# Start of the first layer: the decay constant and the memory sum of squares move to GpSimd, the memory-key products take other PSUM banks with a later norm broadcast, and the first input loads go on the scalar DMA queue

A Trainium2 kernel in Tile, reviewed for correctness before it was run.

## The reference

~~~python
import jax, jax.numpy as jnp
from jax import lax
import numpy as np
D_MODEL = 1024
BATCH = 1
SEQ = 1024
DEPTH = 2
N_A_LAYERS = DEPTH // 2
N_B_LAYERS = DEPTH - N_A_LAYERS
HEAD_DIM = 64
MIX_WIDTH = D_MODEL
MEM_HEADS = 4
MEM_WIDTH = MEM_HEADS * HEAD_DIM
N_MEM = 256
LRU_WIDTH = MIX_WIDTH - MEM_WIDTH
LRU_BLOCKS = 6
LRU_BLOCK = LRU_WIDTH // LRU_BLOCKS
CONV_WIDTH = 4
LRU_C = 8.0
SWA_Q_HEADS = (MIX_WIDTH - MEM_WIDTH) // HEAD_DIM
SWA_KV_HEADS = 4
SWA_GROUP = SWA_Q_HEADS // SWA_KV_HEADS
KV_WIDTH = SWA_KV_HEADS * HEAD_DIM
WINDOW = 128
BLOCK = 128
ROPE_DIM = HEAD_DIM // 4
ROPE_THETA = 500000.0
D_FF = -(-8 * D_MODEL // (3 * 256)) * 256
A_IN_WIDTH = 2 * LRU_WIDTH + MEM_WIDTH
B_IN_WIDTH = SWA_Q_HEADS * HEAD_DIM + MEM_WIDTH
EPS = 1e-6
NEG_INF = -1e30
kernel_name = "hybrid_rglru_swa_sink_yoco"
def rms_norm(x, g):
    xf = x.astype(jnp.float32)
    y = xf * lax.rsqrt(jnp.mean(xf * xf, axis=-1, keepdims=True) + EPS)
    return (y * g.astype(jnp.float32)).astype(x.dtype)
def rope_tables(seq):
    inv_freq = 1.0 / (ROPE_THETA ** (jnp.arange(0, ROPE_DIM, 2, dtype=jnp.float32) / ROPE_DIM))
    ang = jnp.arange(seq, dtype=jnp.float32)[:, None] * inv_freq[None, :]
    return jnp.cos(ang), jnp.sin(ang)
def apply_partial_rope(x, cos, sin):
    half = ROPE_DIM // 2
    xr = x[..., :ROPE_DIM].astype(jnp.float32)
    x1, x2 = xr[..., :half], xr[..., half:]
    c = cos[None, :, None, :]
    s = sin[None, :, None, :]
    rot = jnp.concatenate([x1 * c - x2 * s, x2 * c + x1 * s], axis=-1).astype(x.dtype)
    return jnp.concatenate([rot, x[..., ROPE_DIM:]], axis=-1)
def causal_depthwise_conv(x, w, b):
    c = x.shape[-1]
    y = lax.conv_general_dilated(
        x, w[:, None, :].astype(x.dtype), window_strides=(1,),
        padding=[(CONV_WIDTH - 1, 0)], dimension_numbers=("NWC", "WIO", "NWC"),
        feature_group_count=c)
    return y + b
def _linear_recurrence_combine(left, right):
    a1, b1 = left
    a2, b2 = right
    return a1 * a2, a2 * b1 + b2
def rg_lru(x, w_r, b_r, w_i, b_i, lam):
    bsz, seq, width = x.shape
    xb = x.reshape(bsz, seq, LRU_BLOCKS, LRU_BLOCK)
    r = jax.nn.sigmoid(jnp.einsum("bshi,hij->bshj", xb, w_r)
                       + b_r.reshape(LRU_BLOCKS, LRU_BLOCK)).reshape(bsz, seq, width)
    i = jax.nn.sigmoid(jnp.einsum("bshi,hij->bshj", xb, w_i)
                       + b_i.reshape(LRU_BLOCKS, LRU_BLOCK)).reshape(bsz, seq, width)
    log_a = LRU_C * r.astype(jnp.float32) * jax.nn.log_sigmoid(lam.astype(jnp.float32))
    a = jnp.exp(log_a)
    mult = jnp.sqrt(jnp.maximum(1.0 - jnp.exp(2.0 * log_a), 0.0))
    first = (jnp.arange(seq) == 0)[None, :, None]
    mult = jnp.where(first, 1.0, mult)
    u = mult * (i * x).astype(jnp.float32)
    _, h = lax.associative_scan(_linear_recurrence_combine, (a, u), axis=1)
    return h.astype(x.dtype)
def sliding_window_attention_with_sinks(q, k, v, sinks):
    bsz, seq = q.shape[0], q.shape[1]
    nb = seq // BLOCK
    qb = q.reshape(bsz, nb, BLOCK, SWA_KV_HEADS, SWA_GROUP, HEAD_DIM)
    def band(t):
        cur = t.reshape(bsz, nb, BLOCK, SWA_KV_HEADS, HEAD_DIM)
        prev = jnp.concatenate([jnp.zeros_like(cur[:, :1]), cur[:, :-1]], axis=1)
        return jnp.concatenate([prev, cur], axis=2)
    kb, vb = band(k), band(v)
    scores = jnp.einsum("bnqkgd,bnckd->bnkgqc", qb, kb).astype(jnp.float32) * (HEAD_DIM ** -0.5)
    qi = jnp.arange(BLOCK)[:, None] + BLOCK
    ci = jnp.arange(2 * BLOCK)[None, :]
    rel = qi - ci
    in_window = (rel >= 0) & (rel < WINDOW)
    has_prev = (jnp.arange(nb) > 0)[:, None, None] | (ci >= BLOCK)[None]
    mask = in_window[None] & has_prev
    scores = jnp.where(mask[None, :, None, None], scores, NEG_INF)
    sink = sinks.astype(jnp.float32).reshape(1, 1, SWA_KV_HEADS, SWA_GROUP, 1, 1)
    m = jnp.maximum(jnp.max(scores, axis=-1, keepdims=True), sink)
    e = jnp.exp(scores - m)
    probs = e / (jnp.sum(e, axis=-1, keepdims=True) + jnp.exp(sink - m))
    out = jnp.einsum("bnkgqc,bnckd->bnqkgd", probs.astype(v.dtype), vb)
    return out.reshape(bsz, seq, SWA_Q_HEADS * HEAD_DIM)
def memory_attention(q, mk, mv):
    bsz, seq = q.shape[0], q.shape[1]
    s = jnp.einsum("bshd,bmhd->bhsm", q, mk).astype(jnp.float32) * (HEAD_DIM ** -0.5)
    p = jax.nn.softmax(s, axis=-1).astype(mv.dtype)
    o = jnp.einsum("bhsm,bmhd->bshd", p, mv)
    return o.reshape(bsz, seq, MEM_WIDTH)
def swiglu_ffn(x, w_in, w_out):
    gu = x @ w_in
    g, u = gu[..., :D_FF], gu[..., D_FF:]
    return (jax.nn.silu(g) * u) @ w_out
def setup_inputs(seed: int = 0) -> dict:
    key = jax.random.key(seed)
    ks = jax.random.split(key, 24)
    def nrm(k, shape, scale):
        return jax.random.normal(k, shape, dtype=jnp.float32) * scale
    def gain(k, shape):
        return 1.0 + 0.05 * jax.random.normal(k, shape, dtype=jnp.float32)
    u = jax.random.uniform(ks[14], (N_A_LAYERS, LRU_WIDTH), dtype=jnp.float32,
                           minval=0.81, maxval=0.998)
    a0 = jnp.sqrt(u)
    lru_lambda = jnp.log(a0) - jnp.log1p(-a0)
    return {
        "x": nrm(ks[0], (BATCH, SEQ, D_MODEL), 1.0),
        "mem": nrm(ks[1], (BATCH, N_MEM, D_MODEL), 1.0),
        "norm_mix_pre": gain(ks[2], (DEPTH, D_MODEL)),
        "norm_mix_post": gain(ks[3], (DEPTH, D_MODEL)),
        "norm_ffn_pre": gain(ks[4], (DEPTH, D_MODEL)),
        "norm_ffn_post": gain(ks[5], (DEPTH, D_MODEL)),
        "mem_norm": gain(ks[6], (D_MODEL,)),
        "w_mem_kv": nrm(ks[7], (DEPTH, D_MODEL, 2 * MEM_WIDTH), D_MODEL ** -0.5),
        "w_in_a": nrm(ks[8], (N_A_LAYERS, D_MODEL, A_IN_WIDTH), D_MODEL ** -0.5),
        "conv_w": nrm(ks[9], (N_A_LAYERS, CONV_WIDTH, LRU_WIDTH), CONV_WIDTH ** -0.5),
        "conv_b": nrm(ks[10], (N_A_LAYERS, LRU_WIDTH), 0.02),
        "w_gate_r": nrm(ks[11], (N_A_LAYERS, LRU_BLOCKS, LRU_BLOCK, LRU_BLOCK), LRU_BLOCK ** -0.5),
        "b_gate_r": nrm(ks[12], (N_A_LAYERS, LRU_WIDTH), 0.02),
        "w_gate_i": nrm(ks[13], (N_A_LAYERS, LRU_BLOCKS, LRU_BLOCK, LRU_BLOCK), LRU_BLOCK ** -0.5),
        "b_gate_i": nrm(ks[15], (N_A_LAYERS, LRU_WIDTH), 0.02),
        "lru_lambda": lru_lambda,
        "norm_kv": gain(ks[16], (D_MODEL,)),
        "w_kv_shared": nrm(ks[17], (D_MODEL, 2 * KV_WIDTH), D_MODEL ** -0.5),
        "w_in_b": nrm(ks[18], (N_B_LAYERS, D_MODEL, B_IN_WIDTH), D_MODEL ** -0.5),
        "sinks": nrm(ks[19], (N_B_LAYERS, SWA_Q_HEADS), 1.0),
        "w_out": nrm(ks[20], (DEPTH, MIX_WIDTH, D_MODEL), MIX_WIDTH ** -0.5),
        "w_ffn_in": nrm(ks[21], (DEPTH, D_MODEL, 2 * D_FF), D_MODEL ** -0.5),
        "w_ffn_out": nrm(ks[22], (DEPTH, D_FF, D_MODEL), D_FF ** -0.5),
    }
def reference(x, mem, norm_mix_pre, norm_mix_post, norm_ffn_pre, norm_ffn_post, mem_norm,
              w_mem_kv, w_in_a, conv_w, conv_b, w_gate_r, b_gate_r, w_gate_i, b_gate_i,
              lru_lambda, norm_kv, w_kv_shared, w_in_b, sinks, w_out, w_ffn_in, w_ffn_out):
    bsz, seq = x.shape[0], x.shape[1]
    n_mem = mem.shape[1]
    cos, sin = rope_tables(seq)
    mem_n = rms_norm(mem, mem_norm)
    h = x
    shared_k = None
    shared_v = None
    for l in range(DEPTH):
        hn = rms_norm(h, norm_mix_pre[l])
        mkv = mem_n @ w_mem_kv[l]
        mk = mkv[..., :MEM_WIDTH].reshape(bsz, n_mem, MEM_HEADS, HEAD_DIM)
        mv = mkv[..., MEM_WIDTH:].reshape(bsz, n_mem, MEM_HEADS, HEAD_DIM)
        if l < N_A_LAYERS:
            a = l
            proj = hn @ w_in_a[a]
            xr = proj[..., :LRU_WIDTH]
            gate = proj[..., LRU_WIDTH:2 * LRU_WIDTH]
            mq = proj[..., 2 * LRU_WIDTH:].reshape(bsz, seq, MEM_HEADS, HEAD_DIM)
            xr = causal_depthwise_conv(xr, conv_w[a], conv_b[a])
            y = rg_lru(xr, w_gate_r[a], b_gate_r[a], w_gate_i[a], b_gate_i[a], lru_lambda[a])
            y = y * jax.nn.gelu(gate)
        else:
            b = l - N_A_LAYERS
            proj = hn @ w_in_b[b]
            q = proj[..., :SWA_Q_HEADS * HEAD_DIM].reshape(bsz, seq, SWA_Q_HEADS, HEAD_DIM)
            mq = proj[..., SWA_Q_HEADS * HEAD_DIM:].reshape(bsz, seq, MEM_HEADS, HEAD_DIM)
            q = apply_partial_rope(q, cos, sin)
            y = sliding_window_attention_with_sinks(q, shared_k, shared_v, sinks[b])
        m_out = memory_attention(mq, mk, mv)
        mixed = jnp.concatenate([y, m_out], axis=-1) @ w_out[l]
        h = h + rms_norm(mixed, norm_mix_post[l])
        f = swiglu_ffn(rms_norm(h, norm_ffn_pre[l]), w_ffn_in[l], w_ffn_out[l])
        h = h + rms_norm(f, norm_ffn_post[l])
        if l == N_A_LAYERS - 1:
            kv = rms_norm(h, norm_kv) @ w_kv_shared
            shared_k = apply_partial_rope(
                kv[..., :KV_WIDTH].reshape(bsz, seq, SWA_KV_HEADS, HEAD_DIM), cos, sin)
            shared_v = kv[..., KV_WIDTH:].reshape(bsz, seq, SWA_KV_HEADS, HEAD_DIM)
    return h
_drawn_inputs = setup_inputs
def setup_inputs(seed=0):
    import zlib
    import numpy as np
    out = dict(_drawn_inputs(seed))
    spreads = {}
    factors = {'mem_norm': 2.816, 'b_gate_r': 8.0, 'b_gate_i': 7.689, 'sinks': 18.023, 'norm_kv': 7.444}
    for name, (base, spread) in spreads.items():
        noise = np.random.default_rng([zlib.crc32(name.encode()), seed]).standard_normal(out[name].shape)
        drawn = base * np.exp(spread * noise) if base else spread * noise
        out[name] = __import__('jax').numpy.asarray(drawn.astype(out[name].dtype))
    for name, factor in factors.items():
        out[name] = (out[name] * factor).astype(out[name].dtype)
    return out
~~~

## The kernel before

This version passed the check below.

Parts that the change does not touch are left out, as marked.

~~~python
from contextlib import ExitStack
import concourse.bass as bass
import concourse.tile as tile
from concourse import mybir
from concourse.masks import make_identity
F32 = mybir.dt.float32
F32R = mybir.dt.float32r
AF = mybir.ActivationFunctionType
ALU = mybir.AluOpType
AX = mybir.AxisListType
P = 128
D = 1024
T = 1024
H = 512
KT = D // P
NM = 256
FF = 2816
NFB = FF // P
NL = 6
EPS = 1e-6
NEG = -8e30
G_MEM, G_MIX_PRE, G_MIX_POST, G_FFN_PRE, G_FFN_POST, G_KV = 0, 8, 24, 40, 56, 72
C_CONV, C_CONVB, C_BR, C_BI, C_LAM, C_SINK = 80, 104, 110, 116, 122, 128
NC_COLS = 140
KSPLIT = 4
PLACED = 48
GATE_PLACE, WARM, MEM_LATE, UNITS_A = 80, 11, 2, ((0, 1, 0), (2, 0, 0))
A_PLACES, F_PLACES, END_PLACES = (72, 84), (10, 20, 108, 118), (30, 48)
PACED_FROM, PACED = 5, 22
W0_PLACE, IN_PLACES = 36, [120 + 10 * k for k in range(8)]
LATE_ORDER = [0, 1, 2, 3, 6, 7, 4, 5]
SPARE = [[("qs", "qs"), ("pb", "pb")], [("pb", "pb"), ("ph", "ph")]]
MIX_TAIL, OUT_LAG, MIX_PLACES = 2, 27, (10, 20, 108, 118)
QUOTA, MEM_UNITS = ([0] * 8 + [1] * 4, [1] * 6 + [2] * 6), (2, 5, 8, 12)
WEIGHT_LEAD, EVICT_LEAD, NORM_LEAD = 1000, 300, 300
NEXT_WEIGHTS = ([("wb", NL), ("wb", NL + 1), ("wk", 0), ("wk", 1), ("wv", 0), ("wv", 1)] +
                [("wb", j) for j in range(NL)] + [("wo", m) for m in range(KT)])
OPEN_LEAD = 150
KEYS = "kf", "pb"
POST_STEPS = range(4, 20, 2)
LATE_PRODUCTS, LAST_STEPS = (2, 5, 3), range(36, 132, 12)
OUT_PARTS = {1: (0, 0), 2: (1, 0), 3: (1, 0), 4: (1, 1), 5: (1, 1), 6: (0, 0), 7: (0, 1)}
NO_SYNC = mybir.DependencyInfo(mybir.DependencyClass.NoSync, mybir.DependencyReason.DATA)
SHUF = list(range(8, 16)) + list(range(0, 8)) + list(range(16, 32))
class Trunk:
    def __init__(self, ctx, tc, a):
        self.tc, self.nc, self.a = tc, tc.nc, a
        self.n = 0
        pool = lambda name, **kw: ctx.enter_context(tc.tile_pool(name=name, **kw))
        self.cp = pool("consts", bufs=1)
        self.ap = pool("act", bufs=16)
        self.fp = pool("acc", bufs=16)
        self.sp = pool("stat", bufs=1)
        self.dp = pool("dram", bufs=1, space=bass.MemoryType.DRAM)
        self.stack = None
        self.marks, self.mms, self.parted = [], [], {}
    def phase(self, name, psum, *pools):
        if self.stack is not None:
            self.stack.close()
        self.stack = ExitStack()
        self.pend, self.outs, self.chain, self.where = [], [], None, {}
        pool = lambda nme, **kw: self.stack.enter_context(
            self.tc.tile_pool(name=f"{nme}_{name}", bufs=1, reuse_waits="tile", **kw))
        for i, tags in enumerate(pools):
            p = pool(f"p{i}")
            self.where.update({tag: (p, n) for tag, n in tags.items()})
        self.ps = {k: (pool(k, space=bass.MemoryType.PSUM), n) for k, n in psum.items()}
    def tile(self, pool, bufs, tag, shape, dt):
        self.n += 1
        return pool.tile(list(shape), dt, tag=tag, bufs=bufs, name=f"{tag}_{self.n}")
    def psum(self, tag, shape=(P, H)):
        return self.tile(*self.ps[tag], tag, shape, F32)
    def t(self, tag, shape=(P, H), dt=F32):
        pool, n = self.where[tag] if tag in self.where else self.where["rest"]
        return self.tile(pool, n, tag, shape, dt)
    def acc_tile(self):
        return self.tile(self.fp, 16, "acc", (P, H), F32)
    def act_tile(self):
        return self.tile(self.ap, 16, "ah", (P, H), F32R), self.tile(self.ap, 16, "al", (P, H), F32R)
# ... lines 80 to 82 left out
    def table(self, *args, **kw):
        ins = self.nc.scalar.activation(*args, **kw)
        if self.chain is not None:
            self.tc.add_manual_dep(ins.ins, self.chain.ins.name, NO_SYNC, reason="activation table order")
# ... lines 87 to 89 left out
    def load(self, src, tag="ld", shape=(P, H)):
        w = src.shape[-1]
        x = self.t(tag, shape)
        self.nc.sync.dma_start(x[:, :w], src)
        return x[:, :w]
    def attend(self, unit=None):
        if unit is not None:
            self.pend.append(unit())
        while len(self.pend) > (unit is not None):
            self.outs.append(self.pend.pop(0)())
    def weight(self, src, gain=None, k=KT, tags=("wh", "wl"), eng=None):
        with self.tc.high_priority(offset=WEIGHT_LEAD):
            return self.load_weight(src, gain, k, tags, eng)
    def load_weight(self, src, gain=None, k=KT, tags=("wh", "wl"), eng=None):
        nc = self.nc
        m = D // k
        raw = self.t("wraw", (P, k, m))
        nc.sync.dma_start(raw, src)
        if gain is not None:
            nc.gpsimd.tensor_tensor(raw, raw, self.cst[:, gain:gain + k].unsqueeze(2).broadcast_to([P, k, m]),
                                    op=ALU.mult)
        wh, wl = (self.t(tag, (P, k, m), F32R) for tag in tags)
        self.split(wh, wl, raw, eng)
        return wh, wl
    def first_weight(self, src, w=None):
        raw = self.t("wraw", (P, KT, P))
        if w is None:
            whole = [self.t(tag, (P, KT, P), F32R) for tag in ("wh", "wl")]
            w = [[x[:, 4 * i:4 * i + 4] for x in whole] for i in range(2)]
        def piece(k0, k1):
            self.nc.sync.dma_start(raw[:, k0:k1], src[:, k0:k1])
            self.split(*(x[:, k0 % 4:k1 - k0 + k0 % 4] for x in w[k0 // 4]), raw[:, k0:k1])
        return w, piece
    def spare(self, i):
        return [[self.quad(self.t(tag, dt=F32R)) for tag in tags] for tags in SPARE[i]]
    def warm(self):
        out = self.psum("oo")
        for _ in range(WARM):
            self.nc.tensor.matmul(out[:, :P], self.ident, self.ident, start=True, stop=True)
    def proj(self, w, act, n, out=None, ks=None):
        nc = self.nc
        if out is None:
            out = self.psum("mm")
        ks = range(KT) if ks is None else ks
        ks = list(ks)
        for i, k in enumerate(ks):
            ah, al = act[n][k]
            wh, wl = (x[:, k % 4] for x in w[k // 4]) if isinstance(w, list) else (x[:, k] for x in w)
            self.mms += [nc.tensor.matmul(out, wh, al, start=i == 0, stop=False),
                         nc.tensor.matmul(out, wh, ah, start=False, stop=False),
# ... lines 140 to 152 left out
    def split_store(self, key, i, raw):
        nc = self.nc
        gain, k = self.next_source(key)[1:]
        if gain is not None:
            g = gain + i * k // 2
            gains = self.cst[:, g:g + k // 2].unsqueeze(2).broadcast_to(list(raw.shape))
            self.after(nc.gpsimd.tensor_tensor(raw, raw, gains, op=ALU.mult), self.evicted)
        if i == 0:
            self.parted[key] = self.dp.tile([2, P, D], F32, name=f"parted_{key[0]}{key[1]}")
        flat = raw.rearrange("p k c -> p (k c)")
        halves = [self.tile(self.fp, 16, "acc", (P, H), F32R) for _ in range(2)]
        self.after(nc.scalar.copy(halves[0], flat), self.evicted)
        nc.vector.tensor_tensor(halves[1], flat, halves[0].bitcast(F32), op=ALU.subtract)
        for x, d in zip(halves, (0, 1)):
            nc.sync.dma_start(self.parted[key][d, :, i * H:i * H + H], x.bitcast(F32))
    def keep(self, key, w):
        self.parted[key] = self.dp.tile([2, P, D], F32, name=f"kept_{key[0]}{key[1]}")
        for x, d in zip(w, self.parted[key]):
            self.nc.sync.dma_start(d.rearrange("p (k c) -> p k c", k=x.shape[1]), x.bitcast(F32))
    def fetch(self, key, k=KT):
        with self.tc.high_priority(offset=WEIGHT_LEAD):
            w = [self.t(tag, (P, k, D // k), F32R) for tag in ("wh", "wl")]
            for x, d in zip(w, self.parted[key]):
                self.nc.sync.dma_start(x.bitcast(F32), d.rearrange("p (k c) -> p k c", k=k))
        return tuple(w)
    def fetch_quads(self, key, prev):
        w = []
        for i in range(2):
            w.append([self.quad(x) for x in self.act_tile()])
            for x, d in zip(w[i], self.parted[key]):
                self.after(self.nc.sync.dma_start(x.bitcast(F32), self.quad(d[:, i * H:i * H + H])), prev)
        return w
    def sumsq(self, s, src, first, w=H, tag="sq", eng=None):
        nc = self.nc
        if first:
            nc.scalar.activation(s, src, AF.Square)
        else:
            q = self.t(tag)
            nc.scalar.activation(q[:, :w], src, AF.Square)
            (eng or nc.vector).tensor_tensor(s, s, q[:, :w], op=ALU.add)
    def sums(self, tiles, who, tags=(), w=H):
        seen = set()
        def take(m, x, q=None):
            i = int(who[m])
            eng, s = tiles[i]
            if i not in seen:
                seen.add(i)
                return self.nc.scalar.activation(s, x, AF.Square)
            if q is None:
                q = self.t(tags[m % len(tags)])[:, :w]
            self.square = self.nc.scalar.activation(q, x, AF.Square)
            self.summed = eng.tensor_tensor(s, s, q, op=ALU.add)
        return take
    def rcol(self, s, tag, w=H):
        nc = self.nc
        nb = w // P
        st = self.psum("oo")
        s = s if isinstance(s, list) else [s]
        cells = [(j, x) for x in s for j in range(nb)]
        self.marks.append([nc.tensor.matmul(st[:, j:j + 1], x[:, j * P:(j + 1) * P], self.ones,
                                            start=i == 0, stop=i == len(cells) - 1)
                           for i, (j, x) in enumerate(cells)])
        rc = self.tile(self.cp, 1, f"rc{tag}", (P, nb), F32)
        self.mean = nc.vector.tensor_scalar(rc, st[:, :nb], 1.0 / D, EPS, op0=ALU.mult, op1=ALU.add)
        self.pow = nc.gpsimd.tensor_tensor(rc, rc, self.mhalf[:, :nb], op=ALU.pow)
        return rc
    def spread(self, rc, rs=None):
        nc = self.nc
        nb = rc.shape[-1]
        br = self.psum("oo")
        self.marks.append([nc.tensor.matmul(br[:, j * P:(j + 1) * P], rc[:, j:j + 1].broadcast_to([P, P]), self.ident,
                                            start=True, stop=True) for j in range(nb)])
        if rs is None:
            return br
        nc.scalar.copy(rs, br[:, :nb * P])
        return rs
    def rstd(self, s, tag, own=None, w=H, copy=True):
        with self.tc.high_priority(offset=NORM_LEAD):
            rc = self.rcol(s, tag, w)
            if not copy:
                return rc, self.spread(rc)
            rs = self.t(own, (P, w)) if own else self.tile(self.sp, 1, f"rs{tag}", (P, w), F32)
            return rc, self.spread(rc, rs)
    def constants(self):
        nc, cp = self.nc, self.cp
        self.ident = cp.tile([P, P], F32, name="ident")
        self.cst = cp.tile([P, NC_COLS], F32, name="cst")
        with self.tc.high_priority(offset=2 * WEIGHT_LEAD):
            nc.sync.dma_start(self.cst, self.a["cst"])
        make_identity(nc, self.ident)
        self.ones = cp.tile([P, 1], F32, name="ones")
        nc.gpsimd.memset(self.ones, 1.0)
        self.mhalf = cp.tile([P, 4], F32, name="mhalf")
        nc.gpsimd.memset(self.mhalf, -0.5)
    def lambda_const(self, prev):
        nc, cp = self.nc, self.cp
        lam = self.cst[:, C_LAM:C_LAM + NL]
        t = [self.t(f"lam{i}", (P, NL)) for i in range(5)]
        e, d, s, s2, h = t
        nc.scalar.activation(e, lam, AF.Abs)
        self.table(e, e, AF.Exp, scale=-1.0)
        self.after(nc.vector.tensor_scalar(d, e, 2.0, None, op0=ALU.add), prev)
        nc.vector.reciprocal(d, d)
        nc.vector.tensor_tensor(s, e, d, op=ALU.mult)
        nc.vector.tensor_tensor(s2, s, s, op=ALU.mult)
        self.after(nc.vector.memset(h, 1.0 / 19.0), prev)
        for q in (17, 15, 13, 11, 9, 7, 5, 3, 1):
            nc.vector.tensor_tensor(h, h, s2, op=ALU.mult)
            nc.vector.tensor_scalar(h, h, 1.0 / q, None, op0=ALU.add)
        nc.vector.tensor_tensor(h, h, s, op=ALU.mult)
        self.after(nc.vector.tensor_scalar(d, lam, 0.0, None, op0=ALU.min), prev)
        self.cl = cp.tile([P, NL], F32, name="cl")
        self.cl2 = cp.tile([P, NL], F32, name="cl2")
        nc.vector.scalar_tensor_tensor(self.cl, h, -2.0, d, op0=ALU.mult, op1=ALU.add)
        nc.vector.tensor_scalar(self.cl2, self.cl, 16.0, None, op0=ALU.mult)
        nc.vector.tensor_scalar(self.cl, self.cl, 8.0, None, op0=ALU.mult)
    def kdup_far(self, kf, r, kh, kl, prev):
        here = slice(r, r + 64)
        low = self.split(kh[here], kl[here], kf[here])
        self.after(self.cast, prev[0])
        self.after(low, prev[1])
        for x in (kh, kl):
            self.nc.sync.dma_start(x[64 - r:128 - r].bitcast(F32), x[here].bitcast(F32))
    def kdup(self, kf, r, kh, kl):
        nc = self.nc
        for o in (0, 64):
            nc.scalar.copy(kh[o:o + 64], kf[r:r + 64])
        for o in (0, 64):
            nc.vector.tensor_tensor(kl[o:o + 64], kf[r:r + 64], kh[r:r + 64].bitcast(F32), op=ALU.subtract)
    def qstack(self, qf, r, qs):
        nc = self.nc
        nc.scalar.copy(qs[r:r + 64], qf[r:r + 64])
        nc.vector.tensor_tensor(qs[64 - r:128 - r], qf[r:r + 64], qs[r:r + 64].bitcast(F32), op=ALU.subtract)
    def mem_kv(self, layer, mact, rcm, rsm):
        nc = self.nc
        kf, vf = (self.t(t).rearrange("p (i c) -> p i c", i=2) for t in ("gr", "gi"))
        for j in range(2):
            if layer == 0:
                with self.tc.high_priority(offset=WEIGHT_LEAD):
                    w, piece = self.first_weight(self.a["wmk"][layer, j], self.spare(1 - j))
                    for i in range(2):
                        piece(4 * i, 4 * i + 4)
            else:
                whole = self.weight(self.a["wmk"][layer, j])
                w = [[x[:, 4 * i:4 * i + 4] for x in whole] for i in range(2)]
            ps = self.psum("mm")
            for k in range(KT):
                wh, wl = (x[:, k % 4] for x in w[k // 4])
                nc.tensor.matmul(ps[:, :NM], wh, mact[k][1], start=k == 0, stop=False)
                nc.tensor.matmul(ps[:, :NM], wh, mact[k][0], start=False, stop=False)
                nc.tensor.matmul(ps[:, :NM], wl, mact[k][0], start=False, stop=k == KT - 1)
            nc.vector.tensor_tensor(kf[:, j], ps[:, :NM], rsm, op=ALU.mult)
        wv = [self.weight(self.a["wmv"][layer, :, 4 * j:4 * j + 4], k=4) for j in range(2)]
        for m in range(2):
            ps = self.psum("mm")
            for k in range(KT):
                wh, wl = wv[k // 4]
                ms = slice(m * P, m * P + P)
                nc.tensor.matmul(ps[:, :NM], mact[k][1][:, ms], wh[:, k % 4], start=k == 0, stop=False)
                nc.tensor.matmul(ps[:, :NM], mact[k][0][:, ms], wh[:, k % 4], start=False, stop=False)
                nc.tensor.matmul(ps[:, :NM], mact[k][0][:, ms], wl[:, k % 4], start=False, stop=k == KT - 1)
            nc.scalar.activation(vf[:, m], ps[:, :NM], AF.Copy, scale=rcm[:, m:m + 1])
        return kf, vf
    def mem_expand(self, kvf, j):
        kf, vf = kvf
        kh = self.t(f"mkh{j * self.mem_tags}", (P, 2, NM), F32R)
        kl = self.t(f"mkl{j * self.mem_tags}", (P, 2, NM), F32R)
        vv = self.t(f"mvv{j * self.mem_tags}", (P, 2, 2, P), F32R)
        for e in range(2):
            self.kdup(kf[:, j], 64 * e, kh[:, e], kl[:, e])
        for m in range(2):
            v3 = vf[:, m, j * P:j * P + P].rearrange("p (h d) -> p h d", d=64)
            self.split(vv[:, m, :, 0:64], vv[:, m, :, 64:128], v3)
        return kh, kl, vv
    def vsplit(self, vv, ps, rc):
        nc = self.nc
        p3 = ps.rearrange("p (h d) -> p h d", d=64)
        return (nc.scalar.activation(vv[:, :, 0:64], p3, AF.Copy, scale=rc),
                nc.vector.scalar_tensor_tensor(vv[:, :, 64:128], p3, rc, vv[:, :, 0:64].bitcast(F32),
                                               op0=ALU.mult, op1=ALU.subtract))
    def ptile(self, pt):
        ph, pl = self.t("ph", dt=F32R), self.t("pl", dt=F32R)
        self.split(ph, pl, pt)
        return ph, pl
    def head_out(self, o, y, r):
        nc = self.nc
        nc.scalar.copy(y[r:r + 64], o[64:128])
        nc.vector.tensor_tensor(y[r:r + 64], o[0:64], y[r:r + 64], op=ALU.add)
    def pairs(self):
        pb = []
# ... lines 343 to 346 left out
    def mem_unit(self, q, e, kv, y):
# ... lines 348 to 354 left out
        for u in range(2):
            sc = self.psum("ss", (P, 2, NM))
            for i in range(2):
                b = 2 * u + i
# ... lines 359 to 365 left out
        for b in range(4):
            nc.gpsimd.tensor_scalar(pbs[b], pbs[b], sm[:, b:b + 1], 1.0, op0=ALU.mult, op1=ALU.mult)
        def out():
            pts = []
            for m in range(2):
                tp = self.psum("tt")
                for b in range(4):
                    nc.tensor.transpose(tp[:, b * P:b * P + P], pbs[b][:, m * P:m * P + P], self.ident)
                pts.append(self.ptile(tp))
            o = self.psum("oo")
            for m in range(2):
                ph, pl = pts[m]
                nc.tensor.matmul(o, vv[:, m, e], pl, start=m == 0, stop=False)
                last = nc.tensor.matmul(o, vv[:, m, e], ph, start=False, stop=m == 1)
            self.head_out(o, y, 64 * e)
            return last
        return out
    def mem_query(self, w, act, n, rs):
# ... lines 384 to 386 left out
    def mem_queries(self, ws, act, rs):
        mm, ps = self.nc.tensor.matmul, [self.psum("gt") for _ in ws]
        for k in range(KT):
            ah, al = act[k]
            for out, w in zip(ps, ws):
                wh, wl = (x[:, k % 4] for x in w[k // 4])
                self.mms += [mm(out, wh, al, start=k == 0, stop=False), mm(out, wh, ah, start=False, stop=False),
                             mm(out, wl, ah, start=False, stop=k == KT - 1)]
        ys = []
        for out in ps:
            ys.append(self.acc_tile())
            self.nc.vector.scalar_tensor_tensor(ys[-1], out, 0.125, rs, op0=ALU.mult, op1=ALU.mult)
        return ys
    def lru_in(self, j, wx, wg, act, n, rs, prev=None):
        nc = self.nc
        xr = self.t("xr", (P, 3 + H))
        if n == 0:
            nc.gpsimd.memset(xr[:, 0:3], 0.0)
        else:
            nc.gpsimd.tensor_copy(xr[:, 0:3], self.halo[:, j])
        nc.vector.tensor_tensor(xr[:, 3:3 + H], self.proj(wx, act, n), rs, op=ALU.mult)
        if n == 0:
# ... lines 409 to 481 left out
    def mix_out(self, layer, y, order, src, early, ld):
        nc = self.nc
        f, s, act = ([None] * KT, [None] * KT), [None, None], [None, None]
        hx = self.dp.tile([D, T], F32, name=f"hx{layer}")
# ... lines 486 to 707 left out
    def out_operands(self, layer, i, p, xs, ws):
# ... lines 709 to 717 left out
        return xs, ws
    def out_step(self, ps, xs, ws, p, cs=slice(0, H), start=True, ms=range(4)):
        mm, (xh, xl), (wh, wl) = self.nc.tensor.matmul, xs, ws
        ins = []
# ... lines 722 to 741 left out
    def after(self, ins, prev):
        self.tc.add_manual_dep(ins.ins, prev.ins.name, NO_SYNC, reason="order of products")
    def pin(self, mms, i, g):
        self.after(g[0], mms[i - 1])
        self.place(mms, [g], [i])
    def place(self, mms, marks, places):
        for i, g in zip(places, marks):
            for x in mms[i:i + PLACED]:
                self.after(x, g[-1])
    def ffn(self, layer, x, act, hx, finish, dst, final):
# ... lines 752 to 784 left out
        self.xz = {i: self.dp.tile([half, P, H], F32, name=f"xz{layer}_{i}", tag=f"xz{layer}_{i}")
                   for i in range(1, 8)}
        self.wz = self.dp.tile([half, 2, P, KT, P], F32, name=f"wz{layer}", tag=f"wz{layer}")
# ... lines 788 to 843 left out
        if not final:
# ... lines 845 to 847 left out
            for x, y in zip(c22, part):
                nc.vector.tensor_tensor(x, x, y, op=ALU.add)
            for i, g in zip(END_PLACES, marks):
                self.after(steps[i], g[-1])
            acts1 = [self.act_tile() for _ in range(KT)]
            r1 = [al.bitcast(F32) for _, al in acts1]
            for k in range(KT):
                nc.sync.dma_start(r1[k], self.part(hx, k, 1))
            def fin():
                s = self.t("s")
                for k in range(KT):
                    self.sumsq(s, f1[k], k == 0)
                rs1 = self.rstd(s, "p")[1]
                return self.ffn_post(f1, rs1, 1, gpost, lambda k: r1[k], dst, acts=acts1)
            return (*h0, w0), fin
        for i, g in zip(END_PLACES, marks):
            self.after(order[5][i], g[-1])
        places = [f"{i}{k}" for i in (1, 3) for k in range(4)]
        tags = [(f"th{x}", f"tl{x}") for x in places] + [("ch", "cl")] * 4
        ops = [self.out_operands(layer, 3, p, self.act_tile(), [self.t(tag, (P, 4, P), F32R) for tag in tags[p]])
               for p in range(half)]
        r1 = resid(1, ["hd"] * 7 + ["x"])
        s22 = self.t("t" + "h20")
        take = self.sums([(nc.gpsimd, s22)], "0000", ("th21", "tl21"))
        for m in range(4):
            take(m, c22[m])
        chunks = [slice(c, c + H // 2) for c in range(0, H, H // 2)]
        rsc = []
        for i, cs in enumerate(chunks):
            ps, mms = [self.psum("mm")[:, cs] for _ in range(4)], []
            for ms in (range(4),) if i == 0 else ([m] for m in range(4)):
                for p in range(half):
                    mms += self.out_step(ps, *ops[p], p, cs, ms=ms)
            if i == 0:
                self.post(f0, rs, 0, gpost, r0, dst, steps=[mms[j] for j in LAST_STEPS])
            qs = []
            for m in range(4):
                q = self.t(f"t{'hl'[i]}2{m}" if (i, m) not in ((0, 0), (0, 1), (1, 1)) else ("wp", "c7", "wp")[i + m])
                q = q[:, :H // 2]
                with self.tc.high_priority(offset=EVICT_LEAD):
                    nc.vector.tensor_tensor(c12[m][:, cs], c12[m][:, cs], ps[m], op=ALU.add)
                    nc.scalar.activation(q, c12[m][:, cs], AF.Square)
                qs.append(q)
# ... lines 891 to 893 left out
    def ffn_post(self, f, rs, n, gpost, resid, dst, steps=(), acts=None):
        nc = self.nc
        acts = acts or [self.act_tile() for _ in range(KT)]
        for k in range(KT):
            ins = nc.vector.scalar_tensor_tensor(f[k], f[k], self.col(gpost + k), rs, op0=ALU.mult, op1=ALU.mult)
            if steps:
                self.after(ins, steps[k])
            nc.vector.tensor_tensor(f[k], f[k], resid(k), op=ALU.add)
            nc.sync.dma_start(self.part(dst, k, n), f[k])
            self.split(*acts[k], f[k])
        return acts, f
    def run(self):
        a = self.a
        self.constants()
        self.h1 = self.dp.tile([D, T], F32, name="h1")
        self.kv1 = [self.dp.tile([P, H], F32, name=f"mkv1_{i}") for i in range(2)]
        common = dict(s=2, sq=1, rsn=2)
        att, small = dict(qs=2, pb=4, ph=2, pl=2), dict(nm=6, sm=6, es=6)
        mix_w = dict(wraw=2, wh=2, wl=2)
        quad = lambda i: {f"t{h}{i}{k}": 1 for h in "hl" for k in range(4)}
        ffn = ({"mm": 7, "oo": 1}, dict(ch=4, cl=4), dict(c1=2, c6=1, c7=1, hd=7, x=1),
               dict(wq=6, wp=4), quad(2), quad(3), quad(1))
        self.phase("a", {"gt": 2, "mm": 3, "ss": 1, "tt": 1, "oo": 1}, mix_w, {**common, "sp": 1}, dict(rest=1),
                   dict(graw=1, gwh=2, gwl=2, xc=2, xh=1, xl=1, gr=2, gi=2, a2=2), att,
                   {**small, "xr": 4, "halo": 1, "carry": 1, **{f"lam{i}": 1 for i in range(5)}})
        spare = [("xr", (P, 3 + H)), ("gr",), ("gi",), ("a2",)]
        mix = self.mix_out(0, *self.layer_a(), a["xT"], (), spare)
        self.phase("f0", *ffn)
        h0, fin = self.ffn(0, *mix, self.h1, False)
        self.phase("b", {"mm": 3, "ss": 2, "tt": 2, "oo": 1}, dict(wh=3, wl=3), common, dict(rest=1), dict(r=1, kf=1),
                   {**att, "qs": 4, "pb": 6}, {**small, "nsink": 1})
        mix = self.layer_b(h0, fin)
        self.phase("f1", *ffn)
        self.ffn(1, *mix, a["out"], True)
        self.stack.close()
    def layer_a(self):
        nc, a = self.nc, self.a
        self.mem_tags = 1
        self.halo = self.t("halo", (P, NL, 3))
        self.carry = self.t("carry", (P, NL))
        def inputs(n, before=()):
            act, xs, loads = [], [], []
            s = self.t("s")
            for k in range(KT):
                if k in before:
                    before[k]()
                x = self.acc_tile()
                loads.append(nc.sync.dma_start(x, a["xT"][k * P:k * P + P, n * H:n * H + H]))
                ah, al = self.act_tile()
                act.append((ah, al))
                xs.append(x)
                g = self.col(G_MIX_PRE + k)
                last = nc.scalar.activation(ah, x, AF.Copy, scale=g)
                nc.vector.scalar_tensor_tensor(al, x, g, ah.bitcast(F32), op0=ALU.mult, op1=ALU.subtract)
            take = self.sums([(nc.vector, s)], "00000000", ("sq", "sp"))
            for k in range(KT):
                ins = take(k, xs[k]) if k == 0 else (take(k, xs[k]), self.square)[1]
                self.after(ins, last)
            return act, self.rstd(s, f"n{n}", "rsn")[1], loads
        def mem_in(square, summed):
            act = []
            s = self.t("s")[:, :NM]
            for q in range(4):
                mr = self.t("a2" if q < 2 else "xc").rearrange("p (i c) -> p i c", i=2)
                nc.sync.dma_start(mr, a["memT"][:, 2 * q:2 * q + 2])
                mh, ml = (x.rearrange("p (i c) -> p i c", i=2) for x in self.act_tile())
                for i in range(2):
                    k = 2 * q + i
                    g = self.col(G_MEM + k)
                    self.after(nc.scalar.activation(mh[:, i], mr[:, i], AF.Copy, scale=g), square)
                    self.after(nc.vector.scalar_tensor_tensor(ml[:, i], mr[:, i], g, mh[:, i].bitcast(F32),
                                                              op0=ALU.mult, op1=ALU.subtract), summed)
                    self.sumsq(s, mr[:, i], k == 0, NM, ("sp", "sq")[i])
                    act.append((mh[:, i], ml[:, i]))
            return act, *self.rstd(s, "m", "xc", NM)
        y = [[None] * KT for _ in range(2)]
        kv = []
        self.warm()
        w0, piece0 = self.first_weight(a["wa"][2 * NL])
        w1, piece1 = self.first_weight(a["wa"][2 * NL + 1], self.spare(0))
        with self.tc.high_priority(offset=WEIGHT_LEAD):
            nxt = inputs(0, {0: lambda: piece0(0, 2), 1: lambda: (piece0(2, 4), piece1(0, 2)),
                             2: lambda: piece1(2, 4), 4: lambda: piece0(4, 8), 5: lambda: piece1(4, 8)})
        mean, prev = self.mean, (self.square, self.summed)
        marks = self.marks[:2]
        self.mms = []
        for n in range(2):
            act, rs = nxt[:2]
            acts = [act, act]
            if n == 0:
                y[n][NL:] = self.mem_queries((w0, w1), act, rs)
            for j in range(2 * n):
                y[n][NL + j] = self.mem_query(self.weight(a["wa"][2 * NL + j]), acts, n, rs)
            units = [lambda q=y[n][NL + j], e=e, j=j: self.mem_unit(q, e, kv[j], q)
                     for j in range(2) for e in range(2)]
            pend = None
            for j0 in range(0, NL, 2):
                cur = []
                for j in (j0, j0 + 1):
                    wx = self.weight(a["wa"][j])
                    wg = self.weight(a["wa"][NL + j], eng=nc.vector)
                    cur.append(self.lru_in(j, wx, wg, acts, n, rs, prev if n == j == 0 else None))
                    if n == 0 and j == 0:
                        for i, g in zip(A_PLACES, marks):
                            self.pin(self.mms, i, g)
                        self.lambda_const(mean)
                        mem = mem_in(*prev)
                        kvf = self.mem_kv(0, *mem)
                    if n == 0 and j == 1:
                        kv.extend(self.mem_expand(kvf, i) for i in range(2))
                        nxt = inputs(1)
                    if n == 0 and j == MEM_LATE:
                        for d, t_ in zip(self.kv1, self.mem_kv(1, *mem)):
                            nc.sync.dma_start(d, t_.rearrange("p i c -> p (i c)"))
                for _ in range(UNITS_A[n][j0 // 2]):
                    self.attend(units.pop(0))
                if pend is not None:
                    self.lru_blocks(pend, n, y, [units.pop(0)])
                pend = cur
            self.lru_blocks(pend, n, y, units)
            self.attend()
            if n == 0:
                for i, x in zip(IN_PLACES, nxt[2]):
                    self.after(x, self.mms[i])
        return y, [6, 7, 0, 1, 2, 3, 4, 5]
    def rope(self, q, ps, tab):
        nc = self.nc
        r = self.t("r")
        nc.vector.tensor_tensor(q, ps, tab[0], op=ALU.mult)
        nc.vector.stream_shuffle(r, ps, SHUF)
        nc.gpsimd.tensor_tensor(r, r, tab[1], op=ALU.mult)
        nc.gpsimd.tensor_tensor(q, q, r, op=ALU.add)
    def swa_unit(self, h, n, q, kk, vv, mask):
        nc = self.nc
# ... lines 1028 to 1036 left out
        for i in range(4):
            if i % 2 == 0:
                pair = self.psum("ss", (P, 2, NM))
            sc = pair[:, i % 2]
            qb = qs[:, i * P:i * P + P]
# ... lines 1042 to 1051 left out
            for b in (i - 1, i) if i % 2 else ():
                nc.vector.tensor_tensor_reduce(pb[b][:, lo[b]:], pair[:, b % 2, lo[b]:], mask[:, lo[b]:], -0.125,
                                               self.nsink[:, h:h + 1], op0=ALU.add, op1=ALU.min,
                                               accum_out=nm[:, b:b + 1])
        self.table(es, nm, AF.Exp, bias=sink)
        for i in range(4):
            self.table(pb[i][:, lo[i]:], pb[i][:, lo[i]:], AF.Exp, bias=nm[:, i:i + 1], scale=-1.0,
                                 accum_out=sm[:, i:i + 1])
        nc.vector.tensor_tensor(sm, sm, es, op=ALU.add)
        nc.vector.reciprocal(sm, sm)
        for i in range(4):
            nc.gpsimd.tensor_scalar(pb[i][:, lo[i]:], pb[i][:, lo[i]:], sm[:, i:i + 1], 1.0,
                                    op0=ALU.mult, op1=ALU.mult)
        def out():
            pts = []
            for c in range(2):
                tp = self.psum("tt")
                pt = self.t("ph", dt=F32R), self.t("pl", dt=F32R)
                i0 = 1 if c == 1 and n == 0 else 0
                for i in range(i0, 4):
                    side = (i + c + 1) % 2
                    nc.tensor.transpose(tp[:, i * P:i * P + P], pb[i][:, side * P:side * P + P], self.ident)
                self.split(pt[0][:, i0 * P:], pt[1][:, i0 * P:], tp[:, i0 * P:])
                pts.append(pt)
            o = self.psum("oo")
            runs = [(0, 0, 2, 0), (2, 2, 4, 0), (1, 1, 3, 1), (3, 3, 4, 1)] + [(-1, 0, 1, 1)] * n
            mms = [(vv[4 * n + b][:, g], x, slice(i0 * P, i1 * P)) for b, i0, i1, c in runs for x in pts[c][::-1]]
            for c, (v, x, sl) in enumerate(mms):
                last = nc.tensor.matmul(o[:, sl], v, x[:, sl], start=c == 0, stop=c == len(mms) - 1)
            self.head_out(o, q, 64 * (h % 2))
            return last
        return out
    def layer_b(self, h0, finish):
        nc, a = self.nc, self.a
        mask = self.t("mask", (P, 2 * P))
        nc.sync.dma_start(mask, a["mask"])
        self.nsink = self.t("nsink", (P, 2 * NL))
        nc.vector.tensor_scalar(self.nsink, self.cst[:, C_SINK:C_SINK + 2 * NL], -1.0, None, op0=ALU.mult)
# ... lines 1090 to 1149 left out
        def units(n):
            us = []
            def mem(j, e):
                if not kv:
                    kv.update({i: self.mem_expand(kvf, i) for i in range(2)})
# ... lines 1155 to 1184 left out
_INS = ["xT", "memT", "cst", "wmk", "wmv", "wa", "wg", "wo", "wi", "wf", "wk", "wv", "wb", "mask", "cos", "sin"]
# ... lines 1186 to 1226 left out
def kernel(**inputs):
# ... lines 1228 to 1233 left out
    for name in _INS:
        arr = arranged[name]
        arrays[f"in_{name}_dram"] = arr
        aps[name] = nc.dram_tensor(f"in_{name}_dram", arr.shape, F32, kind="ExternalInput").ap()
    aps["out"] = nc.dram_tensor("out_0_dram", (D, T), F32, kind="ExternalOutput").ap()
# ... lines 1239 to 1242 left out
~~~

## The change

The change shortens the opening of layer A. The small polynomial for the log-sigmoid of lambda and the memory sum-of-squares additions move from VectorE to GpSimd, which frees VectorE for weight splits and evictions. The two memory-key products go to the "gt" banks, idle after the memory queries, so that TensorE can go on through the first memory-value product before it runs the broadcast of the memory norm. The first three input tiles are loaded from the scalar queue so that their issue overlaps that of the first weights on the sync queue.

~~~diff
--- before.py
+++ after.py
@@ -39,8 +39,9 @@
 KEYS = "kf", "pb"
 POST_STEPS = range(4, 20, 2)
 LATE_PRODUCTS, LAST_STEPS = (2, 5, 3), range(36, 132, 12)
 OUT_PARTS = {1: (0, 0), 2: (1, 0), 3: (1, 0), 4: (1, 1), 5: (1, 1), 6: (0, 0), 7: (0, 1)}
+HEAD = 3
 NO_SYNC = mybir.DependencyInfo(mybir.DependencyClass.NoSync, mybir.DependencyReason.DATA)
 SHUF = list(range(8, 16)) + list(range(0, 8)) + list(range(16, 32))
 class Trunk:
     def __init__(self, ctx, tc, a):
@@ -243,30 +244,31 @@
         self.ones = cp.tile([P, 1], F32, name="ones")
         nc.gpsimd.memset(self.ones, 1.0)
         self.mhalf = cp.tile([P, 4], F32, name="mhalf")
         nc.gpsimd.memset(self.mhalf, -0.5)
-    def lambda_const(self, prev):
-        nc, cp = self.nc, self.cp
+    def lambda_const(self):
+        nc, cp, po = self.nc, self.cp, self.nc.gpsimd
         lam = self.cst[:, C_LAM:C_LAM + NL]
         t = [self.t(f"lam{i}", (P, NL)) for i in range(5)]
         e, d, s, s2, h = t
         nc.scalar.activation(e, lam, AF.Abs)
         self.table(e, e, AF.Exp, scale=-1.0)
-        self.after(nc.vector.tensor_scalar(d, e, 2.0, None, op0=ALU.add), prev)
+        po.tensor_scalar(d, e, 2.0, 0.0, op0=ALU.add, op1=ALU.add)
         nc.vector.reciprocal(d, d)
-        nc.vector.tensor_tensor(s, e, d, op=ALU.mult)
-        nc.vector.tensor_tensor(s2, s, s, op=ALU.mult)
-        self.after(nc.vector.memset(h, 1.0 / 19.0), prev)
+        po.tensor_tensor(s, e, d, op=ALU.mult)
+        po.tensor_tensor(s2, s, s, op=ALU.mult)
+        po.memset(h, 1.0 / 19.0)
         for q in (17, 15, 13, 11, 9, 7, 5, 3, 1):
-            nc.vector.tensor_tensor(h, h, s2, op=ALU.mult)
-            nc.vector.tensor_scalar(h, h, 1.0 / q, None, op0=ALU.add)
-        nc.vector.tensor_tensor(h, h, s, op=ALU.mult)
-        self.after(nc.vector.tensor_scalar(d, lam, 0.0, None, op0=ALU.min), prev)
+            po.tensor_tensor(h, h, s2, op=ALU.mult)
+            po.tensor_scalar(h, h, 1.0 / q, 0.0, op0=ALU.add, op1=ALU.add)
+        po.tensor_tensor(h, h, s, op=ALU.mult)
+        po.tensor_scalar(d, lam, 0.0, 0.0, op0=ALU.min, op1=ALU.add)
         self.cl = cp.tile([P, NL], F32, name="cl")
         self.cl2 = cp.tile([P, NL], F32, name="cl2")
-        nc.vector.scalar_tensor_tensor(self.cl, h, -2.0, d, op0=ALU.mult, op1=ALU.add)
-        nc.vector.tensor_scalar(self.cl2, self.cl, 16.0, None, op0=ALU.mult)
-        nc.vector.tensor_scalar(self.cl, self.cl, 8.0, None, op0=ALU.mult)
+        po.tensor_scalar(h, h, -2.0, 0.0, op0=ALU.mult, op1=ALU.add)
+        po.tensor_tensor(self.cl, h, d, op=ALU.add)
+        po.tensor_scalar(self.cl2, self.cl, 16.0, 0.0, op0=ALU.mult, op1=ALU.add)
+        po.tensor_scalar(self.cl, self.cl, 8.0, 0.0, op0=ALU.mult, op1=ALU.add)
     def kdup_far(self, kf, r, kh, kl, prev):
         here = slice(r, r + 64)
         low = self.split(kh[here], kl[here], kf[here])
         self.after(self.cast, prev[0])
@@ -282,9 +284,9 @@
     def qstack(self, qf, r, qs):
         nc = self.nc
         nc.scalar.copy(qs[r:r + 64], qf[r:r + 64])
         nc.vector.tensor_tensor(qs[64 - r:128 - r], qf[r:r + 64], qs[r:r + 64].bitcast(F32), op=ALU.subtract)
-    def mem_kv(self, layer, mact, rcm, rsm):
+    def mem_kv(self, layer, mact, rcm, rsm, spread=None):
         nc = self.nc
         kf, vf = (self.t(t).rearrange("p (i c) -> p i c", i=2) for t in ("gr", "gi"))
         for j in range(2):
             if layer == 0:
@@ -294,9 +296,9 @@
                         piece(4 * i, 4 * i + 4)
             else:
                 whole = self.weight(self.a["wmk"][layer, j])
                 w = [[x[:, 4 * i:4 * i + 4] for x in whole] for i in range(2)]
-            ps = self.psum("mm")
+            ps = self.psum("mm" if spread is None else "gt")
             for k in range(KT):
                 wh, wl = (x[:, k % 4] for x in w[k // 4])
                 nc.tensor.matmul(ps[:, :NM], wh, mact[k][1], start=k == 0, stop=False)
                 nc.tensor.matmul(ps[:, :NM], wh, mact[k][0], start=False, stop=False)
@@ -309,9 +311,11 @@
                 wh, wl = wv[k // 4]
                 ms = slice(m * P, m * P + P)
                 nc.tensor.matmul(ps[:, :NM], mact[k][1][:, ms], wh[:, k % 4], start=k == 0, stop=False)
                 nc.tensor.matmul(ps[:, :NM], mact[k][0][:, ms], wh[:, k % 4], start=False, stop=False)
-                nc.tensor.matmul(ps[:, :NM], mact[k][0][:, ms], wl[:, k % 4], start=False, stop=k == KT - 1)
+                last = nc.tensor.matmul(ps[:, :NM], mact[k][0][:, ms], wl[:, k % 4], start=False, stop=k == KT - 1)
+            if m == 0 and spread is not None:
+                self.after(spread[0], last)
             nc.scalar.activation(vf[:, m], ps[:, :NM], AF.Copy, scale=rcm[:, m:m + 1])
         return kf, vf
     def mem_expand(self, kvf, j):
         kf, vf = kvf
@@ -937,9 +941,10 @@
             for k in range(KT):
                 if k in before:
                     before[k]()
                 x = self.acc_tile()
-                loads.append(nc.sync.dma_start(x, a["xT"][k * P:k * P + P, n * H:n * H + H]))
+                queue = nc.scalar if n == 0 and k < HEAD else nc.sync
+                loads.append(queue.dma_start(x, a["xT"][k * P:k * P + P, n * H:n * H + H]))
                 ah, al = self.act_tile()
                 act.append((ah, al))
                 xs.append(x)
                 g = self.col(G_MIX_PRE + k)
@@ -962,9 +967,9 @@
                     g = self.col(G_MEM + k)
                     self.after(nc.scalar.activation(mh[:, i], mr[:, i], AF.Copy, scale=g), square)
                     self.after(nc.vector.scalar_tensor_tensor(ml[:, i], mr[:, i], g, mh[:, i].bitcast(F32),
                                                               op0=ALU.mult, op1=ALU.subtract), summed)
-                    self.sumsq(s, mr[:, i], k == 0, NM, ("sp", "sq")[i])
+                    self.sumsq(s, mr[:, i], k == 0, NM, ("sp", "sq")[i], nc.gpsimd)
                     act.append((mh[:, i], ml[:, i]))
             return act, *self.rstd(s, "m", "xc", NM)
         y = [[None] * KT for _ in range(2)]
         kv = []
@@ -973,9 +978,9 @@
         w1, piece1 = self.first_weight(a["wa"][2 * NL + 1], self.spare(0))
         with self.tc.high_priority(offset=WEIGHT_LEAD):
             nxt = inputs(0, {0: lambda: piece0(0, 2), 1: lambda: (piece0(2, 4), piece1(0, 2)),
                              2: lambda: piece1(2, 4), 4: lambda: piece0(4, 8), 5: lambda: piece1(4, 8)})
-        mean, prev = self.mean, (self.square, self.summed)
+        prev = self.square, self.summed
         marks = self.marks[:2]
         self.mms = []
         for n in range(2):
             act, rs = nxt[:2]
@@ -995,11 +1000,11 @@
                     cur.append(self.lru_in(j, wx, wg, acts, n, rs, prev if n == j == 0 else None))
                     if n == 0 and j == 0:
                         for i, g in zip(A_PLACES, marks):
                             self.pin(self.mms, i, g)
-                        self.lambda_const(mean)
+                        self.lambda_const()
                         mem = mem_in(*prev)
-                        kvf = self.mem_kv(0, *mem)
+                        kvf = self.mem_kv(0, *mem, self.marks[-1])
                     if n == 0 and j == 1:
                         kv.extend(self.mem_expand(kvf, i) for i in range(2))
                         nxt = inputs(1)
                     if n == 0 and j == MEM_LATE:
~~~

## The check

The check is the build for the chip, then a run in the instruction-level simulator with its race detector on. The run must end, and the outputs must be finite and agree with the reference within bounds. The ways it can end:

A. it passes
B. a data race: two accesses to the same memory (SBUF, PSUM or DRAM) that nothing orders, a PSUM bank conflict among them
C. a semaphore race: a wait that different increments can meet, or an increment or clear that is not ordered with a wait and can change what the wait sees
D. deadlock or hang: instructions wait on each other for ever, whether the build finds the cycle, the simulator stops, or the run times out
E. NaN or inf turns up in an output or on the way
F. wrong values: finite, but they differ from the reference by more than the check allows
G. a read of memory that was never written or still holds another tile's data, or an access out of bounds
H. the build refuses the kernel: no space, an operand or instruction that the hardware rules do not allow, or a check of the builder such as low-precision accumulation
I. the chip stops the program with an error

## The review, before the run

The riskiest edit is the new ordering edge `self.after(spread[0], last)` together with `self.psum("mm" if spread is None else "gt")`. It makes an earlier-traced matmul wait for a later-traced one, so a slot cycle is the first suspect.

**Which instructions are tied.** `self.marks[-1]` is read after `mem_in` returns. The last append there is made by `spread` inside `rstd`, so it is the two-matmul broadcast for memory. The second of these writes the same bank and follows the first. `pin` already uses the same forward form, `self.after(g[0], mms[i - 1])`.

**"gt" (2 slots).**
- `mem_queries` takes both and releases them at the multiply by the n=0 `rs`.
- Key products j=0 and j=1 then take both and hold them until `rsm` exists, which is after value product m=0.
- Value products use "mm", so they never wait for a "gt" slot.
- The gate of the first `lru_in` cannot be in "gt" either. `A_PLACES` pins the n=0 broadcast behind `mms[83]`, inside that gate's 24 products, so a third "gt" tile there would already have blocked the passing version.
- Any later "gt" user is traced after `mem_kv(0)` and waits for a key eviction.

**"mm" (3 slots).** The first `lru_in` takes two and value m=0 the third. Value m=1 reuses one that is released by n=0's `rs`, not by `rsm`.

**"oo" (1 slot).** The order is warm, n=0 sums, n=0 broadcast, memory sums, memory broadcast. Value m=0 needs none of these after it, and `rcm` comes from the sums, before the broadcast.

**Weights for value m=0.**
- "wh" and "wl" have 2 slots, used in the order w0, wx, wg, wv0, wv1. wv1 waits for wg's products, which wait only for the n=0 broadcast.
- The key weights sit in `spare`: "pb" has 4 slots, w1 uses 2, key j=0 uses 2, and key j=1 reuses w1's after the memory queries.
- "wraw" is freed by the splits. None of these waits on `rsm`, so there is no cycle.

**`rsm` in "xc".** It still takes its slot after the two `mr` tiles and is held until `mem_kv(1)`, as before. `kf[:, j]` reads `rsm` through an ordinary tracked dependency. `mem_kv(1, *mem)` leaves `spread=None` and keeps the old path.

**PSUM contents.** Each key product starts with `start=k == 0` and stops at the last k. It writes and reads `[:, :NM]` of its own full bank, so no two accumulation groups are open in one bank.

**GpSimd and memory rules.** The PSUM page of the Trainium skill forbids GpSimd any PSUM access. Every moved operand is SBUF: the `lam*` tiles, `cst`, `cl`, `cl2`, `s` and `q`. Elementwise in-place work stays in each core's own partitions, and Tile supplies the waits. `reciprocal` remains on VectorE, with tracked handoffs on `d` both ways.

**Lambda numerics.** With s = e/(2+e), the loop still gives h = atanh(s). The old fused −2·h + d becomes an exact multiply by −2 and then one add. `cl2` is taken from `cl` before `cl` is scaled by 8, so the factors 16 and 8 stand. Every added `op1=ALU.add` with 0.0 changes nothing that matters. `d` is overwritten by min(lam, 0) only after `s` has read the reciprocal. The dropped `after` edges were NoSync scheduling edges, not data protection.

**Memory sum of squares.** k=0 initialises `s` by activation, and later additions keep the same fp32 order on another engine.

**Scalar-queue loads.** k=0..2 write fresh "acc" tiles from a read-only input with no cast, which suits that queue. Consumers wait on tracked DMA completion. The DMA page of the Trainium skill says queues are unordered with each other, but no load here relies on such order.

**Least trust.** The forward edge over the single "oo" slot deserves the least trust, then whether the build takes `ALU.min` in a GpSimd `tensor_scalar`. The code already shows two-op `tensor_scalar` and even `ALU.pow` on that engine, so a refusal is unlikely.

Chances: A 87%, B 2%, C 1%, D 4%, E 0.5%, F 1%, G 1%, H 3%, I 0.5%.

Forecast: A

## The result

The version passed the check. It also gave the right result on a Trainium2 chip.

## Which parts matter

Each of these was run through the same check:

- the change without its part at lines 313 to 313 (from `nc.tensor.matmul(ps[:, :NM], mact[k][0][:, ms], wl[:, k % 4], start=Fa`) of the kernel before: passed the check

## Why

The evidence shows a pass of the check and a right result on the chip. It also shows that the check still passes when the product line keeps its old form and the `if m == 0` edge below it is left out. That decides one point: the edge `self.after(spread[0], last)` is not needed to pass the check. It shapes the schedule, and what had to be shown is that it closes no cycle. The rest below is reading; the other parts were not run separately.

**Forward edge and PSUM slots.** In code order, `mem_in` traces the memory broadcast. `mem_kv` then traces key products j=0 and j=1, then value products m=0 and m=1. The edge makes the earlier-traced broadcast wait for the last product of value m=0.
- The keys hold both "gt" slots until `kf[:, j]` is evicted with `rsm`, so they wait for the broadcast.
- Value m=0 takes an "mm" slot, since only the key line changed to `self.psum("mm" if spread is None else "gt")`. Its eviction uses `rcm`, which comes from the sums and not from the broadcast. Its weights reuse "wh" and "wl" slots whose earlier products wait at most for the n=0 broadcast. By the code as read, nothing that value m=0 waits for leads back to `rsm`.

A small slip would have closed the loop: the same "gt" choice on the value line. Value m=0 would wait for a "gt" slot held by the earlier keys. The keys would wait for `rsm`, and the broadcast behind `rsm` would wait for value m=0. Not run.

**The tile that the edge names.** `mem = mem_in(*prev)` runs before `self.marks[-1]` is read, and `spread` appends last inside `rstd`. The two memory broadcast matmuls are therefore the ones named. `mem_in` returns `act, *self.rstd(...)`, so the fifth argument of `mem_kv` is the mark list. The later call `self.mem_kv(1, *mem)` leaves `spread=None` and keeps "mm".

**Reused "gt" banks.** The memory queries used them first and release them at their multiply by `rs`. Each key product opens with `start=k == 0`, so no old sum is added. Only `[:, :NM]` is written and read.

**Weights of the keys.** "pb" has 4 slots: w1 takes 2 and key j=0 takes 2. Key j=1 needs 2 more of "pb" and both of "qs", all of which come back once the memory queries are done. None of these waits for `rsm`.

**Lambda on GpSimd.** All operands are SBUF, which matters because that engine cannot access PSUM. The work is elementwise within a partition, and Tile orders the handoff to `nc.vector.reciprocal(d, d)` and back. Splitting the fused −2·h + d costs no rounding, because a multiply by −2 is exact. `cl2` is formed before `cl` is scaled by 8. Swapping those two lines would have made `cl2` eight times too large. Not run.

**Sum of squares.** `sumsq` still seeds `s` at k=0 by activation and adds in the same order; only the adding engine differs. The dropped `after` edges in `lambda_const` used `NO_SYNC`, so they guarded no data.

**Scalar-queue loads.** The condition `n == 0 and k < HEAD` limits them to three first-time "acc" tiles out of 16 slots, so they wait for no earlier user of a slot. Consumers wait for DMA completion through Tile.

**Not settled.** `lru_in` is only partly printed, so that its gate is not in "gt" is inferred from the `A_PLACES` count and the pass of the earlier version, not read from a line. No run isolates the "gt" move, the GpSimd move or the queue change, and no run times any of them.

## On a chip

A simulator pass leaves open whether the move pays on silicon: the GPSIMD page of the Trainium skill gives GpSimd about half the speed of VectorE on two-input elementwise work, with a shared SBUF interface. The right result on the chip closes the question of values for that run; no timing is shown.

## The review in hindsight

The forecast was right. The step that decided it was following who holds "gt" and until when: "Value products use "mm", so they never wait for a "gt" slot", together with "`rcm` comes from the sums, before the broadcast". Those two lines, with its counts for "mm", "oo" and the weights, argue that the forward edge does not come back on itself.

The review also closed the smaller doubts by code: the "pb" count over w1 and both keys, the order of `cl2` and `cl`, and the `NO_SYNC` nature of the dropped edges. Its remaining doubt, `ALU.min` on GpSimd, was answered by the build. The edge that it trusted least turned out to do no harm, since the version passed, and not to be needed for the check, since the run without it also passed; giving deadlock only a few percent fitted the argument. No real flaw stands out.

## What to carry to other kernels

When an edge makes an earlier-traced instruction wait for a later one, list every slot and operand that the later one needs and who holds or produces it, and check that none of these releases or producers depends on the earlier instruction. Here the split of keys in "gt" and values in "mm" keeps the loop open. When elementwise work moves to GpSimd, check that every operand is in SBUF and that each edge dropped was scheduling only and not data protection.
